# A change to a kernel

A Trainium2 kernel in raw Bass. Each change is traced through the code before it is run; then its result is given, and at the end why.

## The inputs

From the reference program:

~~~python
D_MODEL = 1024
BATCH = 1
SEQ = 128
DEPTH = 2
DEC_BATCH = 1
DEC_SEQ = 512
PAST_LEN = 128
GRID_W = 64
N_EVEN = (DEPTH + 1) // 2
N_ODD = DEPTH // 2
NA_HEADS = 8
NA_HEAD_DIM = 64
NA_ROWS = 8
NA_COLS = 16
MLA_HEADS = 8
MLA_Q_RANK = 384
MLA_KV_RANK = 256
MLA_NOPE_DIM = 64
MLA_ROPE_DIM = 32
MLA_V_DIM = 64
RET_HEADS = 4
RET_DK = D_MODEL // RET_HEADS
RET_DV = 2 * D_MODEL // RET_HEADS
RET_CHUNK = 128
FFN_DIM = ((8 * D_MODEL // 3 + 127) // 128) * 128
N_MOD = 9
Q_BLOCK = 128
ROPE_BASE = 10000.0
EPS = 1e-6
NA_WIDTH = NA_HEADS * NA_HEAD_DIM
MLA_OUT = MLA_HEADS * MLA_V_DIM
EVEN_IN = 3 * NA_WIDTH + MLA_Q_RANK + MLA_KV_RANK + MLA_ROPE_DIM
RET_IN = 2 * RET_HEADS * RET_DK + 3 * RET_HEADS * RET_DV
kernel_name = 'hybrid_diffusion_na_mla_retention_step'
_drawn_inputs = setup_inputs
def setup_inputs(seed: int = 0) -> dict:
    key = jax.random.key(seed)
    ks = iter(jax.random.split(key, 32))
    f32 = jnp.float32
    D = D_MODEL
    def nrm(shape, scale):
        return jax.random.normal(next(ks), shape, f32) * scale
    base_decay = jnp.log(1.0 - 2.0 ** (-5.0 - jnp.arange(RET_HEADS, dtype=f32)))
    return {
        'x_prompt': nrm((BATCH, SEQ, D), 1.0),
        'x_sample': nrm((DEC_BATCH, DEC_SEQ, D), 1.0),
        'c': nrm((DEC_BATCH, D), 1.0),
        'cache_na_k': nrm((DEC_BATCH, N_EVEN, PAST_LEN, NA_HEADS, NA_HEAD_DIM), 1.0),
        'cache_na_v': nrm((DEC_BATCH, N_EVEN, PAST_LEN, NA_HEADS, NA_HEAD_DIM), 1.0),
        'cache_mla_ckv': nrm((DEC_BATCH, N_EVEN, PAST_LEN, MLA_KV_RANK), 1.0),
        'cache_mla_krope': nrm((DEC_BATCH, N_EVEN, PAST_LEN, MLA_ROPE_DIM), 1.0),
        'state_ret': nrm((DEC_BATCH, N_ODD, 2, RET_HEADS, RET_DK, RET_DV), 0.5),
        'c_ctx': nrm((D,), 1.0),
        'norm_g': 1.0 + nrm((DEPTH, 3, D), 0.05),
        'ada_w': nrm((DEPTH, D, N_MOD * D), 0.5 * D ** -0.5),
        'ada_b': nrm((DEPTH, N_MOD * D), 0.02),
        'ffn_w13': nrm((DEPTH, 2, D, 2 * FFN_DIM), D ** -0.5),
        'ffn_w2': nrm((DEPTH, 2, FFN_DIM, D), FFN_DIM ** -0.5),
        'mix_w_in': nrm((N_EVEN, D, EVEN_IN), D ** -0.5),
        'mla_q_norm': 1.0 + nrm((N_EVEN, MLA_Q_RANK), 0.05),
        'mla_kv_norm': 1.0 + nrm((N_EVEN, MLA_KV_RANK), 0.05),
        'mla_w_uq': nrm((N_EVEN, MLA_Q_RANK, MLA_HEADS * (MLA_NOPE_DIM + MLA_ROPE_DIM)), MLA_Q_RANK ** -0.5),
        'mla_w_ukv': nrm((N_EVEN, MLA_KV_RANK, MLA_HEADS * (MLA_NOPE_DIM + MLA_V_DIM)), MLA_KV_RANK ** -0.5),
        'na_rpb': nrm((N_EVEN, NA_HEADS, 2 * NA_ROWS - 1, 2 * NA_COLS - 1), 0.05),
        'mix_w_out': nrm((N_EVEN, NA_WIDTH + MLA_OUT, D), (NA_WIDTH + MLA_OUT) ** -0.5),
        'ret_w_in': nrm((N_ODD, D, RET_IN), D ** -0.5),
        'ret_log_decay': base_decay[None, None, :] * (1.0 + nrm((N_ODD, 2, RET_HEADS), 0.1)),
        'ret_w_out': nrm((N_ODD, RET_HEADS * RET_DV, D), (RET_HEADS * RET_DV) ** -0.5),
        'final_norm_g': 1.0 + nrm((D,), 0.05),
    }
def setup_inputs(seed=0):
    import zlib
    import numpy as np
    out = dict(_drawn_inputs(seed))
    spreads = {}
    factors = {'cache_na_k': 3.336,
     'cache_mla_ckv': 6.46,
     'cache_mla_krope': 8.0,
     'mla_q_norm': 8.0,
     'na_rpb': 64.0}
    for name, (base, spread) in spreads.items():
        noise = np.random.default_rng([zlib.crc32(name.encode()), seed]).standard_normal(out[name].shape)
        drawn = base * np.exp(spread * noise) if base else spread * noise
        out[name] = __import__('jax').numpy.asarray(drawn.astype(out[name].dtype))
    for name, factor in factors.items():
        out[name] = (out[name] * factor).astype(out[name].dtype)
    return out
~~~

## The kernel

This version passes the check below. Parts that the changes do not touch are left out, as marked.

~~~python
import math
from contextlib import ExitStack
import numpy as np
import concourse.bass as bass
from concourse import mybir
D = 1024
P = 128
KD = D // P
NCTX, NLAT, PAST = 128, 512, 128
T = NCTX + NLAT
HT = T // 2
NT = T // P
# ... lines 13 to 15 left out
MLH, QR, KVR, NOPE, ROPE, VD = 8, 384, 256, 64, 32, 64
RH, DK, DV = 4, 256, 512
F = 2816
FT = F // P
# ... lines 20 to 26 left out
F0 = [sum(ROUNDS[:r]) for r in range(len(ROUNDS))]
PER = [BW // (nf * P) for nf in ROUNDS]
RB = [2 * F0[r] + sum(KD // per for per in PER[:r]) for r in range(len(ROUNDS))]
FFN_BLOCKS = 2 * FT + sum(KD // per for per in PER)
CLASSIC = (4, 2, 2, 2)
T_PAIR = (1, 0, 0, 0)
EM_BLOCKS = 31
RET_HEAD_BLOCKS = 20
# ... lines 35 to 43 stand in the diff
ADA_AT = [0, ADA_FFN[0] + ADA_EM, ADA_FFN[0] + ADA_EM + ADA_FFN[1]]
ADA_RET = ADA_AT[2] + ADA_FFN[2]
FFN_AT = [0, FFN_BLOCKS + EM_BLOCKS, 2 * FFN_BLOCKS + EM_BLOCKS,
# ... lines 47 to 79 left out
SQ_DONE = [sum(MH[n] + 2 * (KD - MH[n]) for n in range(nn)) for nn in range(8)]
SQ_ADDS = [sum(MH[n] - 1 + 2 * (KD - MH[n]) for n in range(nn)) for nn in range(8)]
X_H0 = [0] + [sum(KD - MH[n] for n in range(1, nn)) for nn in range(1, 8)]
DN = [0] + [sum(KD - MH[n] + 3 for n in range(1, nn)) for nn in range(1, 8)]
# ... lines 84 to 106 left out
def seventh(q, f):
    return sum(FT - c for c in CLASSIC[:q]) + f - CLASSIC[q]
# ... lines 109 to 113 left out
    slot, after = {}, {}
    at, turn = 2 * ((FFN_AT[q] + shift) % RING), FFN_AT[NFFN] + 1
# ... lines 116 to 121 left out
        at, turn = at + halves, turn + 1
# ... lines 123 to 136 left out
    order, at = [], 0
# ... lines 138 to 160 left out
def build(nc, a):
# ... lines 162 to 164 left out
    with ctx:
        base = -(-nc.sbuf_base // 32) * 32
        cursor = [base]
        def place(name, cols, dt=fp32, at=None):
            off = cursor[0] if at is None else at
            t = nc.alloc_sbuf_tensor_at(name, [P, cols], dt, offset=off)
            if at is None:
                cursor[0] += -(-cols // 8) * 32
            return t[:, :]
# ... lines 174 to 180 left out
        h2f = place("h2", KD * 2 * T, f32r)
        h2 = h2f.rearrange("p (k s t) -> p k s t", k=KD, s=2)
# ... lines 183 to 223 left out
        g_at = cursor[0]
        g2f = place("g2", 6 * 2 * T, f32r)
        g2 = g2f.rearrange("p (k s t) -> p k s t", k=6, s=2)
        e_at = g_at + 4 * 2 * T * 4
        f_at = g_at + 6 * 2 * T * 4
        tscr = place("tscr", 4 * HT, at=g_at + 5 * 2 * T * 4).rearrange("p (k t) -> p k t", k=4)
# ... lines 230 to 235 stand in the diff
        tmp_q = place("tmp_q", 3 * T, at=f_at + 4 * T * 4).rearrange("p (a t) -> p a t", a=3)
        swu = place("swu", 3 * HT, at=f_at + 4 * T * 4).rearrange("p (a t) -> p a t", a=3)
        cond0 = place("cond0", BW, at=f_at + 4 * T * 4 + 3 * HT * 4)
# ... lines 239 to 250 left out
        qz = [place(f"qz{h}", T, at=g_at + h * T * 4) for h in range(NAH)]
# ... lines 252 to 274 left out
        cq2 = h2
# ... lines 276 to 284 left out
        el[0] = g_at
# ... lines 286 to 310 left out
        def sem(name):
            names[name] = ctx.enter_context(nc.semaphore(name))
            return names[name]
# ... lines 314 to 334 left out
        h_odd, h_sum, h_val = sem("h_odd"), sem("h_sum"), sem("h_val")
        left_hi, left_lo, left_free, left_sum = sem("left_hi"), sem("left_lo"), sem("left_free"), sem("left_sum")
        p_copied, u2_done, v_done = sem("p_copied"), sem("u2_done"), sem("v_done")
# ... lines 338 to 343 stand in the diff
        em_ld, em_ld2, em_ld3, em_ld4 = sem("em_ld"), sem("em_ld2"), sem("em_ld3"), sem("em_ld4")
        esq_done, est_mm = sem("esq_done"), sem("est_mm")
        e_var, e_pow, e_diag, e_rb = sem("e_var"), sem("e_pow"), sem("e_diag"), sem("e_rb")
# ... lines 347 to 375 left out
        def slot_of(n):
# ... lines 377 to 379 left out
            return (n + SHIFT[sum(down_block(q, LAST, 0) <= n for q in range(NFFN))]) % RING
# ... lines 381 to 387 left out
        def cond_of(b):
            if b >= ADA_RET:
                return raw_of("a", b)
            return cond_em[:, b % 2, :] if ADA_FFN[0] <= b < ADA_AT[1] else (cond0, cond1)[b % 2]
# ... lines 392 to 401 left out
        def wait_slot(engine, q, key):
# ... lines 403 to 405 left out
            elif user[1] < 5:
# ... lines 407 to 417 left out
        def t_part(v, i):
            return e2[:, v, :, i, :]
        def t_value(v):
# ... lines 421 to 428 stand in the diff
            return e2s[:, k // 4, k % 4, 1, :]
        def keys_of(b, na):
# ... lines 431 to 476 left out
        def _(pool):
            def add_square(nn, k, h):
# ... lines 479 to 483 left out
                pool.tensor_tensor(acc_sq, acc_sq, new_sq, ALU.add).then_inc(sq_add, 1)
# ... lines 485 to 514 left out
            def low_part(nn, h, k):
                pool.wait_ge(h_hi, chunk(nn, h, k))
                value = h_value(h, k) if nn in NORM_BEFORE else half_of(tmp_u[:, k % 4, :], h)
                pool.tensor_tensor(half_of(h2[:, k, 1, :], h), value,
                                   half_of(h2[:, k, 0, :], h).bitcast(fp32), ALU.subtract).then_inc(h_odd, 1)
            def row_load(to):
                pool.dma_start(to.rearrange("p s c -> p (s c)"), a["crow"].to_broadcast([P, 2 * BW])
                               ).then_inc(crow_ld, 16)
            def condition_load(b):
                pool.wait_ge(ada_op, worked(b - 2))
# ... lines 525 to 532 stand in the diff
            pool.wait_ge(ada_mm, 2)
            row_load(crow)
            for h in range(2):
# ... lines 536 to 540 left out
            for b in range(2):
                condition_load(ADA_FFN[0] + b)
            norm_pow(1)
            for b in range(2, ADA_EM):
                condition_load(ADA_FFN[0] + b)
# ... lines 546 to 550 left out
            pool.wait_ge(ada_op, worked(ADA_FFN[0] + ADA_EM - 1))
# ... lines 552 to 557 left out
            for h in range(NAH):
# ... lines 559 to 566 left out
                for b, n0, n1, m0 in ((1, 8, 32, 0), (2, 0, 32, 24), (4, 0, 24, 56)):
                    n = n1 - n0
                    dst = bias[h % 2][:, NA_BIAS[b]:NA_BIAS[b] + n * ROWS].rearrange("p (n r) -> p n r", r=ROWS)
                    ins = pool.tensor_tensor(dst, r3[:, n0:n1, :],
                                             colmask[:, m0:m0 + n].rearrange("p (n o) -> p n o", o=1)
                                             .to_broadcast([P, n, ROWS]), ALU.add)
# ... lines 573 to 583 left out
            for hd in range(RH):
# ... lines 585 to 623 left out
                g = NSTEP * (hd + 1)
                tt, ss = STEPS[-1][0:2]
                pool.wait_ge(r_on, g)
# ... lines 627 to 632 stand in the diff
            def split(n, slot=None):
                if n >= NBLOCKS:
                    return
                loaded(act, "w", n)
                act.wait_ge(wt_free, n + 1)
                act.activation(w2[:, slot_of(n), 0, :], raw_of("w", n), ACT.Copy).then_inc(wt_hi, 1)
            def split_in(q, n):
# ... lines 640 to 642 left out
                act.activation(w2[:, slot_of(n), 0, 0:cols], raw_of("w", n)[:, 0:cols], ACT.Copy).then_inc(wt_hi, 1)
            def left_high(q, f, n, m):
                if 1 <= m <= 4:
                    act.wait_ge(left_sum, 4 * seventh(q, f) + m)
                    act.activation(left(q, f, m, 0), left_value(q, f, m), ACT.Copy).then_inc(left_hi, 1)
                    return
                b, half = (n + 1, 1) if m == 6 else (n, m // 5)
                loaded(act, "w", b)
                wait_slot(act, q, product(q, f, m))
                act.activation(left(q, f, m, 0), quarter(b, half), ACT.Copy).then_inc(left_hi if m == 0 else wt_hi, 1)
# ... lines 653 to 661 stand in the diff
                elif h == 0:
                    act.wait_ge(x_h0, X_H0[nn] + k - MH[nn] + 1)
                else:
# ... lines 665 to 667 left out
                elif nn:
# ... lines 669 to 678 left out
            def norm_tail(nn, ready, l, s, second=lambda: None, third=lambda: None):
# ... lines 680 to 685 left out
                for h in range(2):
                    for k in range(KD if l is not None else 0):
                        act.wait_ge(n_u, chunk(nn, h, k))
                        if nn in NORM_BEFORE:
# ... lines 690 to 694 left out
                            act.activation(half_of(h2[:, k, 0, :], h), h_value(h, k), ACT.Copy).then_inc(h_hi, 1)
# ... lines 696 to 698 left out
                        for c0, c1, st in half_parts(h):
                            ins = act.activation(tmp_u[:, k % 4, c0:c1] if odd else h2[:, k, 0, c0:c1],
                                                 tmp_u[:, k % 4, c0:c1], ACT.Identity,
                                                 bias=mod[:, NMOD * l + 3 * s, k, st:st + 1])
                        if odd:
                            ins.then_inc(h_sum, 1)
                            act.wait_ge(h_sum, 8 * (nn == 4) + 4 * h + k // 2 + 1)
                            ins = act.activation(half_of(h2[:, k, 0, :], h), half_of(tmp_u[:, k % 4, :], h), ACT.Copy)
# ... lines 707 to 713 left out
            def first_result(sg, s):
                act.wait_ge(left_free, 5 * sg + 1)
                act.activation(swu[:, s, :], ps[:, 4 * s, 0:HT], ACT.Copy).then_inc(p_copied, 1)
            def second_result(sg, s):
# ... lines 718 to 720 left out
                act.activation(swu[:, 2, :], ps[:, 4 * s + 2, 0:HT], ACT.Copy).then_inc(p_copied, 1)
            def first_pairs(q, r, u):
# ... lines 723 to 729 left out
                elif seven:
# ... lines 731 to 735 left out
                    split_in(q, n + 3)
                act.wait_ge(wt_free, done(n + 1))
                act.activation(tmp_s[:, u % 2, :], pair(2 * (u % 2)), ACT.Silu).then_inc(silu_done, 1)
# ... lines 739 to 748 stand in the diff
                    second_result(seventh(q, f + 1), (u + 1) % 2)
                    left_high(q, f + 1, n + 2, 4)
                    t_high(q, 3)
# ... lines 752 to 754 left out
                elif seven:
                    left_high(q, f + 1, n + 2, 5)
                    left_high(q, f + 1, n + 2, 6)
            def seven_products(q, r, u):
# ... lines 759 to 762 left out
                def first_half_high(f, u):
                    act.wait_ge(up_free, FT * q + f + 3)
                    act.activation(g2[:, u, 0, 0:HT], tmp_g[:, u % 2, 0:HT], ACT.Copy).then_inc(g_half, 1)
# ... lines 766 to 796 left out
                act.activation(g2[:, u, 0, HT:T], tmp_g[:, s, HT:T], ACT.Copy).then_inc(g_half, 1)
# ... lines 798 to 842 left out
            for j in range(2):
                act.wait_ge(ada_op, 16 * (j + 1))
                act.activation(acc[0:2, j, :], bank2(j)[0:2, :], ACT.Copy).then_inc(ada_rowc, 1)
# ... lines 846 to 856 left out
            act.wait_ge(ada_op, worked(ADA_FFN[0] - 1))
            act.dma_start(ka[:, :, 0:PAST], a["cache_k"]).then_inc(em_ld, 16)
            act.dma_start(ckvr[:, :, 0:PAST], a["cache_ckv"]).then_inc(em_ld2, 16)
            for e in range(13):
# ... lines 861 to 864 left out
                if 5 <= e < 9:
                    act.activation(qz[2 * (e - 5)][0:64], src[0:64], ACT.Copy, scale=NAD ** -0.5)
                    act.activation(qz[2 * (e - 5) + 1][64:128], src[64:128], ACT.Copy, scale=NAD ** -0.5
                                   ).then_inc(em_ev, 1)
                else:
                    dst = cqr[:, e, :] if e < 3 else ckvr[:, e - 3, PAST:] if e < 5 else ka[:, e - 9, PAST:]
                    act.activation(dst, src, ACT.Copy).then_inc(em_ev, 1)
# ... lines 872 to 891 left out
            def latent_hi(j):
                if j < 3:
                    act.activation(ctx_of(cq2[:, j, 0, :]), ctx_of(cqr[:, j, :]), ACT.Copy)
                    act.activation(by_rows(lat_of(cq2[:, j, 0, :])), by_columns(lat_of(cqr[:, j, :])), ACT.Copy
                                   ).then_inc(c_hi, 1)
                else:
                    act.activation(ckv2[:, j - 3, 0, :], ckvr[:, j - 3, :], ACT.Copy).then_inc(c_hi, 1)
            def exp_unit(g, na):
# ... lines 900 to 902 left out
                if na and b:
                    act.activation(sbs[g % 3][:, 0:nk], sbs[g % 3][:, 0:nk], ACT.Exp, bias=negmax[:, g % 3:g % 3 + 1],
                                   scale=-1.0, accum_out=rsum[:, g % 3:g % 3 + 1]).then_inc(s_exp, 1)
                else:
                    if g >= 3:
                        act.wait_ge(t_mm, g - 2)
                    act.activation(sbs[g % 3][:, 0:nk], score_bank(g)[:, 0:nk], ACT.Exp,
                                   bias=negmax[:, g % 3:g % 3 + 1],
                                   scale=1.0 if na else (NOPE + ROPE) ** -0.5,
                                   accum_out=rsum[:, g % 3:g % 3 + 1]).then_inc(s_exp, 1)
            def pt_evac(g):
# ... lines 914 to 917 left out
                if b == 0:
                    act.activation(pt_ctx, turned(g)[:, 0:P], ACT.Copy).then_inc(t_ev, 1)
                else:
                    n = 3 if g < NU else 5
                    act.activation(pt[:, 0:n, (b - 1) * P:b * P],
                                   turned(g)[:, 0:n * P].rearrange("p (k q) -> p k q", k=n), ACT.Copy).then_inc(t_ev, 1)
            def o_head(p, v):
                act.wait_ge(pv_mm, 10 * p + 5 * v + 5)
                r = slice(64 * v, 64 * v + 64)
                act.activation(lat_of(g2[r, p, 0, :]), ps[r, NA_OUT[v], :], ACT.Copy)
                act.activation(ctx_of(g2[r, p, 0, :]), ps[r, 7, v * P:v * P + P], ACT.Copy
                               ).then_inc(o_hi if v else oe_hi, 1)
            def o_part(p, base):
# ... lines 931 to 933 left out
                act.activation(lat_of(g2[:, p, 0, :]), ps[:, 6, :], ACT.Copy)
                act.activation(ctx_of(g2[:, p, 0, :]), ps[:, 7, 0:P], ACT.Copy).then_inc(o_hi, 1)
            exp_unit(0, True)
            act.wait_ge(em_kr, 1)
            for t in range(len(V_AT)):
# ... lines 939 to 942 left out
                if t == 2:
                    act.activation(va_na[6][64:128], ps[64:128, V_BANK[t], :], ACT.Copy)
                if t == 4:
                    act.activation(va_na[7][0:64], ps[0:64, V_BANK[t], :], ACT.Copy)
                act.activation(va_ctx if t == 0 else va_na[V_OF[t]], ps[:, V_BANK[t], :], ACT.Copy
# ... lines 948 to 971 left out
            for t in range(6):
# ... lines 973 to 976 left out
                act.activation(va[:, t, :], ps[:, 2 + t, :], ACT.Copy).then_inc(vb_ev, 1)
            for p in range(4):
                n = n0 + 23 + p
                split(n + LEAD, (n + LEAD) % RING)
                for hh in range(2):
                    act.wait_ge(mp_mm, 2 * p + hh + 1)
                    act.activation(qb[0:NOPE, 2 * p + hh, :], pair((3 * p + hh) % 4)[0:NOPE], ACT.Copy
# ... lines 984 to 1019 left out
            def begin(hd):
# ... lines 1021 to 1028 left out
                for s in range(2):
                    c = s * RH + hd
                    act.activation(rtab[:, s, :], rcon[:, s, :], ACT.Exp, scale=lgn[:, c:c + 1]).then_inc(r_tab, 1)
                for s in range(2):
                    c = s * RH + hd
                    act.activation(rtab[:, 2 + s, :], rcon[:, 4 + s, :], ACT.Exp, scale=lgn[:, c:c + 1])
                    act.activation(kdec[:, c:c + 1], rpos[:, s:s + 1], ACT.Exp, scale=lgn[:, c:c + 1])
                    act.activation(cdec[:, c:c + 1], rpos[:, 2:3], ACT.Exp, scale=lgn[:, c:c + 1]).then_inc(r_tab, 1)
# ... lines 1037 to 1039 left out
            for hd in range(RH):
# ... lines 1041 to 1044 left out
                for t in range(NT):
                    act.activation(rv[:, t, :], ps[:, H.v_banks[t], :], ACT.Copy).then_inc(r_ev, 1)
                act.wait_ge(r_tab, 4 * hd + 4)
                for s in range(2):
                    for u in range(4):
                        lead((H.gb if s else H.gf) + u)
                        for t in RET_KT[u] if s == 0 else ():
                            act.wait_ge(r_kt, NT * hd + t + 1)
                            for d in range(2):
                                ins = act.activation(rkt[:, d, t, :], ps[:, 5 + t % 3, 0:DK], ACT.Copy,
                                                     scale=kdec[:, d * RH + hd:d * RH + hd + 1])
# ... lines 1056 to 1060 left out
                for i in range(NSTEP):
# ... lines 1062 to 1068 left out
                    act.activation(ron[:, g % 2, :], ps[:, 2 + i % 2, :], ACT.Identity,
                                   bias=hst[:, g % 2, 3:4], scale=hst[:, g % 2, 2:3]).then_inc(r_on, 1)
# ... lines 1071 to 1073 left out
                act.activation(g2[:, 0:4, 0, 0:NCTX], ps[:, 0, :].rearrange("p (j t) -> p j t", j=4), ACT.Copy)
                for j in range(4):
                    act.wait_ge(r_yt, 4 * hd + j + 1)
                    act.activation(lat_of(g2[:, j, 0, :]), ps[:, 4 + j, :], ACT.Copy).then_inc(o_hi, 1)
# ... lines 1078 to 1090 left out
        def _(dve):
# ... lines 1092 to 1096 left out
            def split(n):
                if n < NBLOCKS:
                    dve.wait_ge(wt_hi, n + 1)
                    slot, cols = slot_of(n), block_cols(n)
                    dve.tensor_tensor(w2[:, slot, 1, 0:cols], raw_of("w", n)[:, 0:cols],
                                      w2[:, slot, 0, 0:cols].bitcast(fp32), ALU.subtract).then_inc(wt_lo, 1)
            def ada_blocks(count, rows=crow):
                for b in range(turned_in[0], turned_in[0] + count):
# ... lines 1105 to 1108 left out
                    for i, (c0, c1, row, to) in enumerate(((0, BW // 2, 0, 0), (BW // 2, BW, 0, 2), (0, BW, 1, 1))):
                        dve.wait_ge(ada_op, worked(b - 1) + i)
                        at = cond_of(b)[:, c0:c1]
                        dve.tensor_tensor_reduce(at if row else unused[b >= ADA_AT[1]], at, rows[:, row, c0:c1], 1.0, 0.0,
                                                 ALU.mult, ALU.add, acol[:, k, to:to + 1]).then_inc(ada_op, 1)
# ... lines 1114 to 1117 left out
            def ada_out(j):
                dve.wait_ge(ada_op, worked(KD * (j - 1) - 1))
                dst, b = mod[:, j, :, :], adab[:, j, :].rearrange("p (m o) -> p m o", o=1)
                link(dve.tensor_tensor(dst, acol[:, :, 0:2], b.to_broadcast([P, KD, 2]), ALU.add))
                dve.tensor_tensor(dst[:, :, 0:1], dst[:, :, 0:1], acol[:, :, 2:3], ALU.add).then_inc(ada_ev, 1)
            def first_out(j):
                dve.wait_ge(ada_mm, j + 1)
                v = 1 - j
                dve.tensor_tensor(mod[:, v, :, :], ps[:, FIRST_BANK[j], 0:16].rearrange("p (m s) -> p m s", s=2),
                                  adab[:, v, :].rearrange("p (m o) -> p m o", o=1).to_broadcast([P, KD, 2]), ALU.add
# ... lines 1128 to 1133 left out
            def half_var(nn, h):
                dve.wait_ge(st_mm, 2 * nn + h + 1)
                dve.tensor_scalar(nvar[0:ST, NS * h:NS * h + NS], ps[0:ST, 6 + h, 0:NS], 1.0 / D, EPS, ALU.mult, ALU.add
# ... lines 1137 to 1143 left out
            def norm_scale(l, s):
                dve.wait_ge(ada_ev, NMOD * l + 3 * s + 2 if l or s else 1)
                link(dve.tensor_scalar(amul, mod[:, NMOD * l + 3 * s + 1], 1.0, None, ALU.add))
                link(dve.tensor_tensor(amul, amul, gcol[:, 3 * l + s, :].rearrange("p (m o) -> p m o", o=1)
                                       .to_broadcast([P, KD, 2]), ALU.mult))
            def half_lines(nn, h, l, s, after):
                xn = x_cols if nn < 2 else x
                dve.wait_ge(n_rb, 2 * nn + h + 1)
                for k in range(KD + 2):
                    if k < KD:
                        if k >= 4 and nn in NORM_BEFORE:
                            dve.wait_ge(h_val, 16 * NORM_BEFORE.index(nn) + 8 * h + k - 3)
                        elif k >= 4:
# ... lines 1157 to 1161 left out
                    if k >= 2 and k % 2 == 0:
                        dve.wait_ge(h_hi, chunk(nn, h, k - 2))
                        if nn in NORM_BEFORE:
                            ins = dve.tensor_tensor(half_of(h2[:, k - 2, 1, :], h), h_value(h, k - 2),
                                                    half_of(h2[:, k - 2, 0, :], h).bitcast(fp32), ALU.subtract)
                        for c0, c1, st in half_parts(h) if nn not in NORM_BEFORE else ():
                            ins = dve.scalar_tensor_tensor(h2[:, k - 2, 1, c0:c1], tmp_u[:, (k - 2) % 4, c0:c1],
                                                           mod[:, NMOD * l + 3 * s, k - 2, st:st + 1],
                                                           h2[:, k - 2, 0, c0:c1].bitcast(fp32), ALU.add, ALU.subtract)
# ... lines 1171 to 1181 left out
            def add_half(m, h, pr, g, count):
# ... lines 1183 to 1185 left out
                for c0, c1, st in half_parts(h):
                    ins = dve.scalar_tensor_tensor(xn[:, m, c0:c1], pair(pr)[:, c0:c1], g[:, m, st:st + 1],
                                                   xn[:, m, c0:c1], ALU.mult, ALU.add)
# ... lines 1189 to 1200 left out
            def add_to_x(m, pr, g, count):
# ... lines 1202 to 1204 left out
                for part, st in ((ctx_of, 0), (lat_of, 1)):
                    ins = dve.scalar_tensor_tensor(part(xn[:, m, :]), part(pair(pr)),
                                                   g[:, m, st:st + 1], part(xn[:, m, :]), ALU.mult, ALU.add)
                ins.then_inc(x_upd, 1)
            def add_by_rows(m, pr, g, count):
                dve.wait_ge(x_upd, count - 1)
                dve.scalar_tensor_tensor(ctx_of(x[:, m, :]), ctx_of(pair(pr)), g[:, m, 0:1], ctx_of(x_cols[:, m, :]),
                                         ALU.mult, ALU.add)
                dve.scalar_tensor_tensor(by_rows(lat_of(x[:, m, :])), by_columns(lat_of(pair(pr))), g[:, m, 1:2],
                                         by_columns(lat_of(x_cols[:, m, :])), ALU.mult, ALU.add).then_inc(x_upd, 1)
            def left_first_sum(q, f, n):
                loaded(dve, "w", n + 1)
                wait_slot(dve, q, product(q, f, 1))
                dve.tensor_tensor(left_value(q, f, 1), quarter(n + 1, 0), quarter(n + 1, 1), ALU.add).then_inc(left_sum, 1)
            def left_second_sum(q, f, n):
# ... lines 1220 to 1222 left out
                dve.tensor_tensor(left_value(q, f, 2), left_value(q, f, 1), quarter(n, 0), ALU.subtract
                                  ).then_inc(left_sum, 1)
            def left_fourth_sum(q, f, n):
                wait_slot(dve, q, product(q, f, 3))
                dve.wait_ge(left_sum, 4 * seventh(q, f) + 2)
                dve.tensor_tensor(left_value(q, f, 3), quarter(n, 1), left_value(q, f, 2), ALU.subtract
                                  ).then_inc(left_sum, 1)
            def left_third_sum(q, f, n):
                wait_slot(dve, q, product(q, f, 4))
                dve.tensor_tensor(left_value(q, f, 4), quarter(n + 1, 0), quarter(n, 0), ALU.subtract
                                  ).then_inc(left_sum, 1)
            def left_low(q, f, n, m):
                sg = seventh(q, f)
                hi, lo = left(q, f, m, 0).bitcast(fp32), left(q, f, m, 1)
                if m >= 5:
                    dve.wait_ge(wt_hi, n + m - 4)
                    dve.tensor_tensor(lo, quarter(n + m - 5, 1), hi, ALU.subtract).then_inc(wt_lo, 1)
# ... lines 1240 to 1243 left out
                dve.tensor_tensor(lo, left_value(q, f, m) if m else quarter(n, 0), hi, ALU.subtract).then_inc(left_lo, 1)
            def t_values(q):
                nn = NORM_BEFORE[q]
                t1, t2, t3 = (t_value(v) for v in range(3))
# ... lines 1248 to 1275 stand in the diff
                last = u + 1 == nf
                seven = not last and f + 1 == CLASSIC[q]
                if last:
                    split(d)
                    split(d + 1)
                elif seven:
# ... lines 1282 to 1291 left out
                if f == T_PAIR[q]:
                    t_values(q)
                dve.wait_ge(silu_done, plain + 1)
                dve.wait_ge(g_lo, FT * q + f + 1)
                dve.tensor_tensor(tmp_g[:, u % 2, :], tmp_s[:, u % 2, :], pair(2 * (u % 2) + 1), ALU.mult
# ... lines 1297 to 1310 stand in the diff
                if f == 0 and q < 2:
                    dve.wait_ge(crow_done, 2 * q + 1)
# ... lines 1313 to 1319 stand in the diff
                elif seven:
                    left_low(q, f + 1, n + 2, 5)
                    left_low(q, f + 1, n + 2, 6)
                    ada_blocks(ADA_UP[q][f])
            def second_value(sg, s):
                dve.wait_ge(p_copied, 2 * sg + 1)
                dve.wait_ge(left_free, 5 * sg + 3)
                dve.tensor_tensor(swu[:, s, :], swu[:, s, :], ps[:, 4 * s + 1, 0:HT], ALU.add).then_inc(u2_done, 1)
            def seven_products(q, r, u):
# ... lines 1329 to 1335 left out
                def third_value():
                    dve.wait_ge(u2_done, sg + 1)
                    dve.wait_ge(left_free, 5 * sg + 4)
                    dve.wait_ge(g_lo, FT * q + f + 1)
                    dve.tensor_tensor(tmp_s[:, s, HT:T], u2, up2, ALU.add).then_inc(c12_done, 1)
                def fourth_value():
                    dve.wait_ge(p_copied, 2 * sg + 2)
                    dve.wait_ge(left_free, 5 * sg + 5)
                    dve.tensor_tensor(v, v, up3, ALU.add).then_inc(v_done, 1)
                first = f == CLASSIC[q]
                def first_half_out(f, n, s):
                    dve.wait_ge(wt_free, done(n + 1))
                    dve.tensor_tensor(tmp_g[:, s, 0:HT], swu[:, s, :], ps[:, 4 * s + 3, 0:HT], ALU.add
# ... lines 1349 to 1353 left out
                def first_half_low(f, u):
                    dve.wait_ge(g_half, 2 * seventh(q, f) + 2)
                    dve.tensor_tensor(g2[:, u, 1, 0:HT], tmp_g[:, u % 2, 0:HT], g2[:, u, 0, 0:HT].bitcast(fp32),
                                      ALU.subtract).then_inc(g_lo, 1)
# ... lines 1358 to 1367 left out
                ada_blocks(ADA_UP[q][f])
# ... lines 1369 to 1393 left out
                dve.tensor_tensor(tmp_g[:, s, HT:T], u2, v, ALU.add).then_inc(c22_done, 1)
# ... lines 1395 to 1404 left out
                dve.tensor_tensor(g2[:, u, 1, HT:T], tmp_g[:, s, HT:T], g2[:, u, 0, HT:T].bitcast(fp32), ALU.subtract)
# ... lines 1406 to 1409 left out
            def ffn(q, l, s):
                nn, n0, xb = NORM_AFTER[q], down_block(q, LAST, 0), FFN_X[q] + 8 * LAST
                for r, nf in enumerate(ROUNDS):
# ... lines 1413 to 1417 left out
                    if r == 0:
                        ada_blocks(ADA_GATE[q])
# ... lines 1420 to 1424 left out
                    for m in range(KD):
# ... lines 1426 to 1430 left out
                        elif nxt[1] < CLASSIC[q]:
                            if m < 6:
                                split(nxt[2] + m - 4)
                        elif m == 4:
                            left_low(*nxt, 0)
                            left_first_sum(*nxt)
                        elif m == 5:
# ... lines 1438 to 1441 left out
                        elif m == 6:
# ... lines 1443 to 1502 left out
            for k in range(1, MH[0]):
# ... lines 1504 to 1506 left out
                dve.tensor_tensor(tmp_q[:, 0, :], tmp_q[:, 0, :], tmp_q[:, sq_slot(k), :], ALU.add).then_inc(sq_add, 1)
            for h in range(2):
                for k in range(MH[0], KD):
                    dve.wait_ge(sq_done, squared(0, k, h))
                    dve.wait_ge(sq_add, summed(0, k, h) - 1)
                    dve.tensor_tensor(half_of(tmp_q[:, 0, :], h), half_of(tmp_q[:, 0, :], h),
                                      half_of(tmp_q[:, sq_slot(k), :], h), ALU.add).then_inc(sq_add, 1)
# ... lines 1514 to 1539 left out
            dve.wait_ge(ada_op, worked(ADA_FFN[0] + ADA_EM - 1))
# ... lines 1541 to 1543 left out
            dve.tensor_scalar(nvar[:, 0:NT], ps[:, 6, 0:NT], 1.0 / QR, EPS, ALU.mult, ALU.add)
            dve.tensor_scalar(nvar[:, NT:2 * NT], ps[:, 6, 8:8 + NT], 1.0 / KVR, EPS, ALU.mult, ALU.add
# ... lines 1546 to 1567 left out
            def latent_lo(j):
                dve.wait_ge(c_hi, j + 1)
                if j < 3:
                    dve.tensor_tensor(ctx_of(cq2[:, j, 1, :]), ctx_of(cqr[:, j, :]),
                                      ctx_of(cq2[:, j, 0, :]).bitcast(fp32), ALU.subtract)
                    dve.tensor_tensor(by_rows(lat_of(cq2[:, j, 1, :])), by_columns(lat_of(cqr[:, j, :])),
                                      by_rows(lat_of(cq2[:, j, 0, :])).bitcast(fp32), ALU.subtract).then_inc(c_lo, 1)
                else:
                    dve.tensor_tensor(ckv2[:, j - 3, 1, :], ckvr[:, j - 3, :], ckv2[:, j - 3, 0, :].bitcast(fp32),
                                      ALU.subtract).then_inc(c_lo, 1)
            def scores(g, na):
# ... lines 1579 to 1582 left out
                if na and b:
# ... lines 1584 to 1587 left out
                    dve.tensor_tensor_reduce(sbs[g % 3][:, 0:nk], src[:, 0:nk], bias[h % 2][:, at:at + nk], -1.0, -NEG,
                                             ALU.add, ALU.min, nm).then_inc(s_neg, 1)
# ... lines 1590 to 1603 left out
            def o_head(p, v):
# ... lines 1605 to 1609 left out
                dve.tensor_tensor(ctx_of(g2[r, p, 1, :]), ps[r, 7, v * P:v * P + P],
                                  ctx_of(g2[r, p, 0, :]).bitcast(fp32), ALU.subtract).then_inc(o_lo if v else oe_lo, 1)
            def o_part(p, base):
# ... lines 1613 to 1615 left out
                dve.tensor_tensor(ctx_of(g2[:, p, 1, :]), ps[:, 7, 0:P],
                                  ctx_of(g2[:, p, 0, :]).bitcast(fp32), ALU.subtract).then_inc(o_lo, 1)
# ... lines 1618 to 1642 left out
            for p in range(4):
                split(n0 + 23 + p + LEAD)
                for hh in range(2):
# ... lines 1646 to 1653 left out
                    dve.tensor_tensor(lat_of(qb[64:96, h, :]), lat_of(qb[64:96, h, :]), rope_tmp[64:96], ALU.add
# ... lines 1655 to 1670 left out
            def rotate(dst, e, scaled, count, pr):
# ... lines 1672 to 1687 left out
                dve.tensor_tensor(lat_of(dst), lat_of(dst), rtmp, ALU.add
# ... lines 1689 to 1700 left out
            for hd in range(RH):
# ... lines 1702 to 1719 left out
                def add_directions(c):
                    t, step = Y_ORDER[c]
                    dve.wait_ge(r_gt, NSTEP * hd + step + 1)
                    dve.tensor_tensor(rg[:, 0, t, :], rg[:, 0, t, :], rg[:, 1, t, :], ALU.add).then_inc(r_y, 1)
                for i, (t, s, reads, makes) in enumerate(STEPS):
# ... lines 1725 to 1731 left out
                    dve.tensor_scalar(hst[:, g % 2, 0:1], bnmv[:, g % 2, 1:2], EPS, None, ALU.add).then_inc(r_bn, 1)
                    if makes:
# ... lines 1734 to 1739 left out
                        else:
# ... lines 1741 to 1744 left out
                            dve.scalar_tensor_tensor(rst[:, s, :], rst[:, s, :], cdec[:, c:c + 1], uu,
                                                     ALU.mult, ALU.add).then_inc(r_supd, 1)
# ... lines 1747 to 1757 left out
                for j in range(4):
                    dve.wait_ge(o_hi, 8 + 4 * hd + j + 1)
                    if j == 0:
                        dve.tensor_tensor(g2[:, 0:4, 1, 0:NCTX], ps[:, 0, :].rearrange("p (j t) -> p j t", j=4),
                                          g2[:, 0:4, 0, 0:NCTX].bitcast(fp32), ALU.subtract)
                    dve.tensor_tensor(lat_of(g2[:, j, 1, :]), ps[:, 4 + j, :],
                                      lat_of(g2[:, j, 0, :]).bitcast(fp32), ALU.subtract).then_inc(o_lo, 1)
# ... lines 1765 to 1777 left out
        def _(pe):
# ... lines 1779 to 1795 left out
            def ch_tiles(ns, prs, h_wait):
                for k in range(KD):
                    h_wait(k)
                    for n, pr in zip(ns, prs):
                        for wi, ri in ((0, 0), (0, 1), (1, 0)):
                            for half in range(2):
                                mm = pe.matmul(pair_half(pr, half), w2[:, slot_of(n), wi, k * P:(k + 1) * P],
                                               h2[:, k, ri, half * HT:(half + 1) * HT],
# ... lines 1804 to 1807 left out
            def of_h(k, ri):
                return h2[:, k, ri, :]
# ... lines 1810 to 1827 left out
            def halves(ns, prs, nn):
                for h in range(2):
                    for k in range(KD):
# ... lines 1831 to 1835 left out
                        for n, pr in zip(ns, prs):
                            for wi, ri in ((0, 0), (0, 1), (1, 0)):
                                mm = pe.matmul(pair_half(pr, h), w2[:, slot_of(n), wi, k * P:(k + 1) * P],
                                               half_of(h2[:, k, ri, :], h), start=(k == 0 and wi == 0 and ri == 0),
# ... lines 1840 to 1855 left out
            def seven_products(q, r, u):
                f, n, s = F0[r] + u, pair_block(q, r, u), u % 2
                sg, first = seventh(q, f), f == CLASSIC[q]
                def multiply(m, bank, rhs, start):
# ... lines 1860 to 1867 left out
                            mm = pe.matmul(ps[:, 4 * s + bank, 0:HT], w2[:, at // 2, wi, c:c + P], rhs(k, ri),
                                           start=start and k + wi + ri == 0, stop=(k == 3 and wi == 1),
                                           skip_group_check=True)
# ... lines 1871 to 1877 stand in the diff
                multiply(2, 1, t_of(1), True)
                pe.wait_ge(p_copied, 2 * sg + 2)
                multiply(3, 2, lambda k, ri: h2[:, 4 + k, ri, HT:T], False)
                multiply(4, 3, t_of(2), True)
# ... lines 1882 to 1888 stand in the diff
                base = m % PER[r] * nf * P
                for k in range(k0, k1):
                    if m == 0:
                        pe.wait_ge(g_lo, FT * q + F0[r] + k + 3)
# ... lines 1893 to 1899 left out
            def first_two(q, r):
                nf = ROUNDS[r]
                pe.wait_ge(up_free, FT * q + F0[r] + nf + 1)
# ... lines 1903 to 1905 left out
            def ffn(q, nn):
                for r, nf in enumerate(ROUNDS):
                    for u in range(nf):
                        f, n = F0[r] + u, pair_block(q, r, u)
                        pe.wait_ge(up_free, FT * q + f + 1)
# ... lines 1911 to 1936 left out
                for h in range(2):
                    for m in range(MH[nn], KD):
# ... lines 1939 to 1944 left out
                        elif m >= MH[nn] + 3:
# ... lines 1946 to 1950 left out
                        elif h and m == KD - 2:
# ... lines 1952 to 2038 left out
            def weight_mm(g, na):
# ... lines 2040 to 2043 left out
                elif not na:
# ... lines 2045 to 2050 left out
            def value_mm(g, na):
# ... lines 2052 to 2061 left out
                elif b:
# ... lines 2063 to 2070 left out
            def dense(n):
                for _ in range(n):
                    pe.matmul(ps[:, 5, :], h2[:, KD - 1, 0, 0:P], h2[:, KD - 1, 0, 0:NLAT], start=True, stop=True)
# ... lines 2074 to 2295 left out
    at = [0]
# ... lines 2297 to 2378 left out
    for at, p in ((0, np.arange(ROWS)), (8, np.arange(GRID_W))):
# ... lines 2380 to 2460 left out
~~~

## The check

Each version is built for the chip and then run in the instruction-level simulator with its race detector on. The run must end, and the outputs must be finite and agree with the reference within bounds. A version can fail by a data race, a semaphore race, a deadlock, NaN or inf, wrong values, a read of memory that it has not written, or a refusal by the build. The simulator fills memory that was never written with NaN and refuses most reads of bytes that still belong to an earlier tile. The race detector takes semaphore waits and drains, with what follows from them, as order. Queue order serves between TensorE's matmuls and transposes, except in the row-tile case below; on another engine it does not order a compute instruction's write after an earlier compute instruction's read, whatever the distance. It also counts as data races, when nothing orders them, two engines on one PSUM bank and 32-partition quadrant, reads included; two matmuls from different row tiles of one tiling mode into one bank and quadrant; and two Pool instructions in which different Q7 cores both read or both write the same 16 partitions, the cores being counted from each operand's start partition. A wait on an engine's compute instruction covers its earlier compute instructions. Most reads of SBUF or PSUM bytes last written under another tensor's name are refused, padding included.

## Change 1, to the kernel above

~~~diff
--- before.py
+++ after.py
@@ -35,9 +35,9 @@
 ADA1 = 2 * KD
 ADA_VECS = 2 * NMOD
 FIRST_BANK = [5, 0]
-ADA_UP = [[2, 1, 2, 0, 0, 2, 0, 1, 0, 1, 0, 2, 0, 1, 0, 1, 0, 1, 0, 1, 0, 0],
-          [0, 0, 0, 1, 0, 1, 0, 1, 0, 1, 0, 0, 0, 1, 0, 1, 0, 0, 0, 1, 0, 0], [0] * FT, [0] * FT]
-ADA_GATE = [1, 2, 0, 0]
+ADA_UP = [[2, 1, 2, 0, 0, 1, 0, 1, 0, 1, 0, 2, 0, 1, 0, 1, 0, 1, 0, 1, 0, 0],
+          [0, 0, 0, 0, 1, 1, 0, 1, 0, 1, 0, 0, 0, 1, 0, 1, 0, 0, 0, 1, 0, 0], [0] * FT, [0] * FT]
+ADA_GATE = [2, 2, 0, 0]
 ADA_DN = [[6, 6, 6, 2], [6, 6, 6, 1], [6, 6, 4, 0], [0] * 4]
 ADA_FFN = [sum(ADA_UP[q]) + ADA_GATE[q] + sum(ADA_DN[q]) for q in range(4)]
 ADA_EM = 16
@@ -230,6 +230,8 @@
         ada1f = place("ada1", ADA1 * BW, at=h_at).rearrange("p (b c) -> p b c", b=ADA1)
         ada1 = [ada1f[:, b:b + 2, :] for b in range(0, ADA1, 2)]
         assert h_at + ADA1 * BW * 4 <= e_h + 3 * 4 * 2 * HT * 4
+        tsum = [place(f"tsum{v}", 4 * HT, at=g_at + (2 + v) * 2 * T * 4).rearrange("p (k t) -> p k t", k=4)
+                for v in range(3)]
         tmp_s = place("tmp_s", 2 * T, at=f_at).rearrange("p (a t) -> p a t", a=2)
         tmp_u = place("tmp_u", 4 * T, at=f_at).rearrange("p (a t) -> p a t", a=4)
         tmp_g = place("tmp_g", 2 * T, at=f_at + 2 * T * 4).rearrange("p (a t) -> p a t", a=2)
@@ -338,6 +340,7 @@
         c12_done, c21_done, c22_done = sem("c12_done"), sem("c21_done"), sem("c22_done")
         silu_half, g1_done, g_half = sem("silu_half"), sem("g1_done"), sem("g_half")
         t_val, t_hi, t_lo = sem("t_val"), sem("t_hi"), sem("t_lo")
+        t_neg, t_sub = sem("t_neg"), [sem(f"t_sub{v}") for v in range(3)]
         dve_step = sem("dve_step")
         pool_step = sem("pool_step")
         em_ev, em_kr, v_mm, v_ev = sem("em_ev"), sem("em_kr"), sem("v_mm"), sem("v_ev")
@@ -421,8 +424,6 @@
             return e2s[:, v, :, 1, :]
         def t_first(q):
             return 4 * sum(c < FT for c in CLASSIC[:q])
-        def t_turn(q, v):
-            return t_first(q) + 1 + v
         def h_value(h, k):
             if h == 0:
                 return e2s[:, 2, k, 1, :] if k < 4 else tscr[:, k - 4, :]
@@ -525,8 +526,16 @@
                 pool.dma_start(cond_of(b), a["ada"][2 * KD + b]).then_inc(cond_ld[b % 2], 16)
             def ffn_conditions(q):
                 pool.wait_ge(h_hi, chunk(NORM_BEFORE[q], 1, KD - 1))
-                for b in range(ADA_AT[q], ADA_AT[q] + ADA_FFN[q]):
+                ahead = 2 + sum(ADA_UP[q][0:T_PAIR[q]])
+                for b in range(ADA_AT[q], ADA_AT[q] + ahead):
                     condition_load(b)
+                t_lows(q)
+                for b in range(ADA_AT[q] + ahead, ADA_AT[q] + ADA_FFN[q]):
+                    condition_load(b)
+            def t_lows(q):
+                for v in range(3):
+                    pool.wait_ge(t_neg, 3 * q + v + 1)
+                    pool.dma_start(t_part(v, 1), tsum[v], accum_op=ALU.add).then_inc(t_sub[v], 16)
             for b in range(2):
                 pool.dma_start(ada1[b], a["ada"][2 * b:2 * b + 2].rearrange("b p c -> p b c")).then_inc(ada1_load[b], 16)
             norm_pow(0)
@@ -627,6 +636,7 @@
                 pool.tensor_tensor(rg[:, ss, tt, :], rg[:, ss, tt, :], ron[:, (g - 1) % 2, :], ALU.mult
                                    ).then_inc(r_gt, 1)
             norm_pow(5)
+            t_lows(3)
             norm_pow(6)
         @block.scalar
         def _(act):
@@ -653,9 +663,11 @@
             def t_high(q, v):
                 act.wait_ge(t_val, t_first(q) + 1 + v)
                 if v < 3:
-                    act.activation(t_part(v, 0), t_value(v), ACT.Copy).then_inc(t_hi, 1)
+                    act.activation(t_part(v, 0), tsum[v], ACT.Copy)
                 else:
                     act.activation(h2[:, 0:4, 0, HT:T], tscr, ACT.Copy).then_inc(t_hi, 1)
+            def t_negative(q, v):
+                act.activation(t_part(v, 1), tsum[v], ACT.Copy, scale=-1.0).then_inc(t_neg, 1)
             def norm_sq(k, nn, ready, h=None):
                 if not nn:
                     act.wait_ge(x_ld[k // 2], 16)
@@ -739,10 +751,17 @@
                 if seven:
                     first_result(seventh(q, f + 1), (u + 1) % 2)
                 if f == T_PAIR[q]:
-                    for v in range(3):
-                        t_high(q, v)
+                    t_high(q, 0)
+                    t_negative(q, 0)
+                    t_high(q, 1)
+                    t_high(q, 2)
+                if f >= 2:
+                    act.wait_ge(t_sub[f - 2], 16 * (q + 1))
                 act.wait_ge(up_free, FT * q + f + 3)
                 act.activation(g2[:, u, 0, :], tmp_g[:, u % 2, :], ACT.Copy).then_inc(g_hi, 1)
+                if f == T_PAIR[q]:
+                    t_negative(q, 1)
+                    t_negative(q, 2)
                 if f == 0 and q < 2:
                     row_silu(crow, 2 * q + 1)
                 if seven:
@@ -1248,28 +1267,20 @@
                 for k in range(4):
                     low_done(dve, nn, 1, k)
                     low_done(dve, nn, 0, k)
-                dve.tensor_tensor(t1, t1, t3, ALU.subtract).then_inc(t_val, 1)
+                dve.tensor_tensor(tsum[0], t1, t3, ALU.subtract).then_inc(t_val, 1)
                 for k in range(4, KD):
                     low_done(dve, nn, 1, k)
                 dve.wait_ge(t_val, t_first(q) + 1)
-                dve.tensor_tensor(t2, t2, t1, ALU.subtract).then_inc(t_val, 1)
+                dve.tensor_tensor(tsum[1], t2, tsum[0], ALU.subtract).then_inc(t_val, 1)
                 dve.wait_ge(t_val, t_first(q) + 2)
-                dve.tensor_tensor(t3, t3, t2, ALU.subtract).then_inc(t_val, 1)
+                dve.tensor_tensor(tsum[2], t3, tsum[1], ALU.subtract).then_inc(t_val, 1)
                 for k in range(4, KD):
                     low_done(dve, nn, 0, k)
-                dve.tensor_tensor(tscr, tscr, t2, ALU.subtract).then_inc(t_val, 1)
-            def t_low(q, v):
-                dve.wait_ge(t_hi, t_turn(q, v))
-                if v == 0:
-                    dve.wait_ge(t_val, t_first(q) + 2)
-                elif v == 1:
-                    dve.wait_ge(t_val, t_first(q) + 4)
-                if v < 3:
-                    dve.tensor_tensor(t_part(v, 1), t_value(v), t_part(v, 0).bitcast(fp32), ALU.subtract
-                                      ).then_inc(t_lo, 1)
-                else:
-                    dve.tensor_tensor(h2[:, 0:4, 1, HT:T], tscr, h2[:, 0:4, 0, HT:T].bitcast(fp32), ALU.subtract
-                                      ).then_inc(t_lo, 1)
+                dve.tensor_tensor(tscr, tscr, tsum[1], ALU.subtract).then_inc(t_val, 1)
+            def t_low(q):
+                dve.wait_ge(t_hi, q + 1)
+                dve.tensor_tensor(h2[:, 0:4, 1, HT:T], tscr, h2[:, 0:4, 0, HT:T].bitcast(fp32), ALU.subtract
+                                  ).then_inc(t_lo, 1)
             def first_pairs(q, r, u):
                 f, n, nf = F0[r] + u, pair_block(q, r, u), ROUNDS[r]
                 plain, d = sum(CLASSIC[:q]) + f, down_block(q, r, 0)
@@ -1297,14 +1308,9 @@
                                   ).then_inc(up_free, 1)
                 if seven:
                     left_third_sum(q, f + 1, n + 2)
-                if f == T_PAIR[q]:
-                    t_low(q, 0)
                 dve.wait_ge(g_hi, plain + 1)
                 dve.tensor_tensor(g2[:, u, 1, :], tmp_g[:, u % 2, :], g2[:, u, 0, :].bitcast(fp32), ALU.subtract
                                   ).then_inc(g_lo, 1)
-                if f == T_PAIR[q]:
-                    t_low(q, 1)
-                    t_low(q, 2)
                 if seven:
                     left_low(q, f + 1, n + 2, 4)
                     second_value(seventh(q, f + 1), (u + 1) % 2)
@@ -1313,7 +1319,7 @@
                 if not seven:
                     ada_blocks(ADA_UP[q][f])
                 else:
-                    t_low(q, 3)
+                    t_low(q)
                 if last:
                     split(d + 2)
                     split(d + 3)
@@ -1871,7 +1877,7 @@
                     mm.then_inc(left_free if m < 5 else wt_free, 1)
                 def t_of(v):
                     if first:
-                        pe.wait_ge(t_lo, t_turn(q, v))
+                        pe.wait_ge(t_sub[v], 16 * (q + 1))
                     return lambda k, ri: e2[:, v, k, ri, :]
                 multiply(0, 0, lambda k, ri: h2[:, k, ri, 0:HT], True)
                 multiply(1, 2, t_of(0), True)
@@ -1882,7 +1888,7 @@
                 multiply(5, 0, lambda k, ri: h2[:, 4 + k, ri, 0:HT], False)
                 pe.wait_ge(v_done, sg + 1)
                 if first:
-                    pe.wait_ge(t_lo, t_turn(q, 3))
+                    pe.wait_ge(t_lo, q + 1)
                 multiply(6, 3, lambda k, ri: h2[:, k, ri, HT:T], False)
             def down_part(q, r, m, pr, k0, k1, h0=0, h1=2):
                 nf, n = ROUNDS[r], down_block(q, r, m)
~~~

### Trace

1. The diff, hunk by hunk.
- `ADA_UP`/`ADA_GATE`: moves ada blocks between steps.
- `tsum`: three fp32 buffers at `g_at + (2 + v) * 2 * T * 4`, over g2.
- `t_neg`, `t_sub[0..2]` added; `t_turn` removed.
- Pool: `ffn_conditions` split around a new `t_lows(q)`, plus `t_lows(3)` after `norm_pow(5)`.
- ACT: `t_high` reads `tsum`, new `t_negative`, a wait on `t_sub[f - 2]`.
- DVE: `t_values` writes `tsum`; `t_low` keeps only the tscr part.
- PE: waits on `t_sub[v]` and `t_lo`.

2. Block counts. ADA_UP[0] loses one at f=5 and ADA_GATE[0] gains one. ADA_UP[1] moves its block from f=3 to f=4. Both ADA_FFN sums stay equal, so ADA_AT, ADA_RET and `worked` numbering keep their values.

3. Space. T=640 and HT=320. A g2 slot is 2*640*4 = 5120 bytes; a `tsum` is 4*320*4 = 5120 bytes. So tsum[0..2] are exactly g2 slots 2, 3, 4, and tscr is slot 5. No new space is taken.

4. Do the sums agree with the old ones? Old in place: t1-t3, t2-t1', t3-t2', tscr-t2'. New: tsum0=t1-t3, tsum1=t2-tsum0, tsum2=t3-tsum1, tscr-tsum1. Same algebra. Within DVE, tsum0 is read after `t_val >= t_first(q) + 1` and tsum1 after `+ 2`; the tscr line follows that same wait. The read-after-write pairs are held by semaphores.

5. Can `t_negative` overwrite an original that is still needed? `t_part(v, 1)` occupies the bytes of `t_value(v)`. v=0: t1 is read only for tsum0, and `t_high(q, 0)` waited for t_val 1; the t_values lines wait `low_done` for h=1, k<4 before that, which covers the low-part readers. v=1: t2 is read for tsum1 after `low_done` k=4..7, and `t_high(q, 1)` waited for t_val 2. v=2: t3 is read for tsum0 and tsum2, and `t_high(q, 2)` waited for t_val 3. All three negations come after their matching wait in ACT's program: t_negative(0) after t_high(0), the others after t_high(2). ACT's own earlier reads of these values fed h_hi, on which the low parts depend.

6. The low value. ACT writes -(tsum rounded to f32r) into the low part; the DMA then adds tsum, giving tsum minus high, which is what DVE used to compute. Pool waits `t_neg >= 3 * q + v + 1`; ACT increments in order 0, 1, 2, three per q, so q=0 has 1..3, q=1 has 4..6 and q=3 has 10..12. The accumulate therefore starts after its seed is complete, and no other writer touches those bytes before `t_sub`.

7. Is the accumulate legal? The Trainium skill (DMA: Bandwidth & Descriptors) gives accumulate to SWDGE only, and a cast, which a float32r destination always implies, to SWDGE only. `pool.dma_start(..., accum_op=ALU.add)` is issued from GpSimd. Both sides are [128, 4, 320] with a contiguous last dimension and partitions in dim 0. The page does not say whether accumulate and cast combine; that remains a build risk, with no printed line against it. The destination was last written as e2 by ACT and is accumulated as e2; the source was written as tsum. No name mismatch arises.

8. Do PE reads see both parts? `t_of(v)` waits `t_sub[v] >= 16 * (q + 1)`. That implies Pool's wait on t_neg, and a wait on an ACT instruction covers earlier ones. t_high(0) precedes t_negative(0), and t_high(1), t_high(2) precede t_negative(1), t_negative(2). So the highs need no t_hi of their own.

9. When are slots 2 to 4 overwritten by g2? q=0 has CLASSIC 4. At f=2 ACT waits t_sub[0]>=16 and then writes slot 2; at f=3 it waits t_sub[1] and writes slot 3. The DMA read is complete; the ACT reads of that tsum precede its t_neg; DVE's read of tsum0 ended by t_val 2, for which t_high(1) waited. DVE's reads of tsum1 end with the tscr line at f=1, which precedes the up_free that ACT awaits at f=3.
Slot 4 at f=4 goes through seven_products: ACT writes its `HT:T` half behind `g1_done` and `wt_free` for done(n), which product 5 releases; the `0:HT` half comes behind `first_half_out`, which waits `wt_free` for done(n+1); and PE awaited t_sub[2] before product 4.
For q=1..3 CLASSIC is 2, so no first pair reaches f>=2; slot 2 is written from f=2 on behind the same waits, after all three t_sub waits. `t_sub[f - 2]` is indexed 0 and 1 only.

10. Does DVE's earlier write to slots 2..4 meet old readers? The preceding FFN or mixer reads g2 through PE, and its results pass through x_upd into the norm before t_values. DVE itself awaited those products. Other tenants of slot 4 in the mixers are in left-out lines.

11. Deadlock through Pool? q=0: ahead = 2 + ADA_UP[0][0] = 4. Loads 0..3 need at most worked(1), which DVE reaches at f=0. Then t_lows needs ACT at f=1. DVE at f=1 takes block 2, already loaded; at f=2 it takes 3 and 4 after g_lo, and block 4's load follows t_lows. ACT at f=2 waits t_sub[0], whose inputs are all from f=1, so the ring does not close. With T_PAIR 1 the third negation follows only f=1's up_free.
q=1 and q=2: ahead = 2, needing worked(ADA_AT[q]-1), all done before that FFN; t_lows needs only ACT at f=0. q=3: t_lows(3) follows norm_pow(5) with no loads. The call lines for q=0..2 are left out, but their condition blocks need `ffn_conditions`.

12. Remaining counters. t_hi now counts only the v=3 copy, one per q, and t_low waits q+1; t_lo likewise for PE product 6. t_val still counts four per q. t_sub[v] gets one DMA per q, and the next q's seed comes after the earlier waits through the norm, so no wait can be met by a mixed count.

13. Weighing. No fault on the printed lines. The riskiest new access is the accumulating DMA on e2's low parts beside g2's reuse of its source; `act.wait_ge(t_sub[f - 2], 16 * (q + 1))` and PE's `pe.wait_ge(t_sub[v], ...)` close it. What remains is the build's view of an accumulate into f32r and unseen tenants of slot 4. The forecast is a pass.

Verdict before the run: it passes the check (chance of passing: 80 in 100).

### Result

The version passed the check. It also gave the right result on a Trainium2 chip.

## Why change 1 passed

A near version failed with a semaphore race:

~~~text
SemaphoreRace: Activation (I-2634) waits for semaphore $170 t_sub >= 16, which can be met by Pool (I-1471) (incremented it to 16) and also by Pool (I-1475) (incremented it to 48): on hardware the wait may pass after either.
~~~

From that version to this one:

~~~diff
--- before.py
+++ after.py
@@ -36,7 +36,7 @@
 ADA_VECS = 2 * NMOD
 FIRST_BANK = [5, 0]
-ADA_UP = [[2, 1, 2, 0, 0, 1, 1, 1, 0, 1, 0, 2, 0, 1, 0, 1, 0, 1, 0, 1, 0, 0],
+ADA_UP = [[2, 1, 2, 0, 0, 1, 0, 1, 0, 1, 0, 2, 0, 1, 0, 1, 0, 1, 0, 1, 0, 0],
           [0, 0, 0, 0, 1, 1, 0, 1, 0, 1, 0, 0, 0, 1, 0, 1, 0, 0, 0, 1, 0, 0], [0] * FT, [0] * FT]
-ADA_GATE = [1, 2, 0, 0]
+ADA_GATE = [2, 2, 0, 0]
 ADA_DN = [[6, 6, 6, 2], [6, 6, 6, 1], [6, 6, 4, 0], [0] * 4]
 ADA_FFN = [sum(ADA_UP[q]) + ADA_GATE[q] + sum(ADA_DN[q]) for q in range(4)]
@@ -341,5 +341,5 @@
         silu_half, g1_done, g_half = sem("silu_half"), sem("g1_done"), sem("g_half")
         t_val, t_hi, t_lo = sem("t_val"), sem("t_hi"), sem("t_lo")
-        t_neg, t_sub = sem("t_neg"), sem("t_sub")
+        t_neg, t_sub = sem("t_neg"), [sem(f"t_sub{v}") for v in range(3)]
         dve_step = sem("dve_step")
         pool_step = sem("pool_step")
@@ -536,5 +536,5 @@
                 for v in range(3):
                     pool.wait_ge(t_neg, 3 * q + v + 1)
-                    pool.dma_start(t_part(v, 1), tsum[v], accum_op=ALU.add).then_inc(t_sub, 16)
+                    pool.dma_start(t_part(v, 1), tsum[v], accum_op=ALU.add).then_inc(t_sub[v], 16)
             for b in range(2):
                 pool.dma_start(ada1[b], a["ada"][2 * b:2 * b + 2].rearrange("b p c -> p b c")).then_inc(ada1_load[b], 16)
@@ -757,5 +757,5 @@
                     t_high(q, 2)
                 if f >= 2:
-                    act.wait_ge(t_sub, 16 * (3 * q + min(f - 1, 3)))
+                    act.wait_ge(t_sub[f - 2], 16 * (q + 1))
                 act.wait_ge(up_free, FT * q + f + 3)
                 act.activation(g2[:, u, 0, :], tmp_g[:, u % 2, :], ACT.Copy).then_inc(g_hi, 1)
@@ -1878,5 +1878,5 @@
                 def t_of(v):
                     if first:
-                        pe.wait_ge(t_sub, 16 * (3 * q + v + 1))
+                        pe.wait_ge(t_sub[v], 16 * (q + 1))
                     return lambda k, ri: e2[:, v, k, ri, :]
                 multiply(0, 0, lambda k, ri: h2[:, k, ri, 0:HT], True)
~~~

`t_lows` issues three accumulating DMAs per FFN, and nothing makes one finish before the next. `pool.wait_ge(t_neg, 3 * q + v + 1)` orders each after its ACT seed only. ACT then reuses the source: at q=0, f=2 it writes g2 slot 2, the bytes of `tsum[0]`. PE also reads each low part separately.

The near version counted all three on one semaphore. Its ACT wait at q=0, f=2 was `16 * (3 * q + min(f - 1, 3))` = 16. The message says that value can be met by Pool I-1471, which brings it to 16, and by I-1475, which brings it to 48; these are likely the v=0 and v=2 DMAs. The Trainium skill's DMA page gives the reason: a DMA's engines post their +1 independently, so with two DMAs in flight on one semaphore a later one can fill the count of an earlier one, and each in-flight slot needs its own semaphore.

Here `.then_inc(t_sub[v], 16)` gives each v its own count, one DMA per q. `act.wait_ge(t_sub[f - 2], 16 * (q + 1))` and `pe.wait_ge(t_sub[v], 16 * (q + 1))` can therefore be met only by the intended DMA. The seed's `t_neg` of the next q comes after this q's products through the norm; part of that chain is left out.

The trace in hindsight. The forecast was right. Step 12 decided it: "t_sub[v] gets one DMA per q", so no wait is met by a mixed count. Steps 6, 8 and 9 close the seed, the PE reads and the slot reuse; their counts recompute.

Step 10 on earlier tenants of slots 2 to 4 and step 11 on the `ffn_conditions` calls rested partly on left-out lines. The result settles both for the checker. Step 7 left open whether the build takes an accumulate into a float32r destination; it does, and the chip's result was right.

To carry over. When several DMAs that can be in flight together replace ordered compute steps, check that each has its own semaphore wherever a consumer waits for one of them alone. Then check that the same semaphore's next DMA is issued only after those waits or after the increments that they count.
